# A change to a kernel

A Trainium2 kernel in Tile for eight cores. Each change is traced through the code before it is run; then its result is given, and at the end why.

## The inputs

From the reference program:

~~~python
D_MODEL = 2048
BATCH = 1
SEQ = 256
DEPTH = 1
D_FF = 5632
POOL_WINDOWS = (2, 4, 8, 16)
POOL_GROUPS = 4
POOL_GROUP_DIM = 256
POOL_WIDTH = POOL_GROUPS * POOL_GROUP_DIM
N_HEADS = 16
N_KV_GROUPS = 4
HEADS_PER_GROUP = N_HEADS // N_KV_GROUPS
HEAD_DIM = 128
Q_WIDTH = N_HEADS * HEAD_DIM
KV_WIDTH = N_KV_GROUPS * HEAD_DIM
CMP_BLOCK = 32
CMP_STRIDE = 16
CMP_HIDDEN = 256
SEL_BLOCK = 64
SEL_TOPK = 16
WINDOW = 512
NSA_Q_BLOCK = 64
N_NSA_BRANCHES = 3
FORCE_BONUS = 1000.0
IN_WIDTH = POOL_WIDTH + Q_WIDTH + 6 * KV_WIDTH + N_NSA_BRANCHES * N_HEADS + 2 * D_MODEL
RMS_EPS = 1e-6
kernel_name = 'hybrid_pool_nsa_macaron_block'
_drawn_inputs = setup_float32
def setup_float32(seed: int = 0) -> dict:
    key = jax.random.key(0)
    k = jax.random.split(key, 23)
    L = DEPTH
    f32 = jnp.float32
    def w(kk, shape, fan_in):
        return jax.random.normal(kk, shape, f32) * (fan_in ** -0.5)
    def gain(kk, shape):
        return 1.0 + 0.02 * jax.random.normal(kk, shape, f32)
    return {
        'x': jax.random.normal(k[0], (BATCH, SEQ, D_MODEL), f32),
        'ffn1_norm': gain(k[1], (L, D_MODEL)),
        'ffn1_w_gate': w(k[2], (L, D_MODEL, D_FF), D_MODEL),
        'ffn1_w_up': w(k[3], (L, D_MODEL, D_FF), D_MODEL),
        'ffn1_w_down': w(k[4], (L, D_FF, D_MODEL), D_FF),
        'mix_norm': gain(k[5], (L, D_MODEL)),
        'w_in': w(k[6], (L, D_MODEL, IN_WIDTH), D_MODEL),
        'pool_w': w(k[7], (L, POOL_GROUPS, POOL_GROUP_DIM, POOL_GROUP_DIM), POOL_GROUP_DIM),
        'pool_scale': gain(k[8], (L, POOL_WIDTH)),
        'cmp_pe_k': 0.1 * jax.random.normal(k[9], (L, CMP_BLOCK, HEAD_DIM), f32),
        'cmp_pe_v': 0.1 * jax.random.normal(k[10], (L, CMP_BLOCK, HEAD_DIM), f32),
        'cmp_k_w1': w(k[11], (L, CMP_BLOCK * HEAD_DIM, CMP_HIDDEN), CMP_BLOCK * HEAD_DIM),
        'cmp_k_w2': w(k[12], (L, CMP_HIDDEN, HEAD_DIM), CMP_HIDDEN),
        'cmp_v_w1': w(k[13], (L, CMP_BLOCK * HEAD_DIM, CMP_HIDDEN), CMP_BLOCK * HEAD_DIM),
        'cmp_v_w2': w(k[14], (L, CMP_HIDDEN, HEAD_DIM), CMP_HIDDEN),
        'w_pool_up': w(k[15], (L, POOL_WIDTH, D_MODEL), POOL_WIDTH),
        'w_nsa_up': w(k[16], (L, Q_WIDTH, D_MODEL), Q_WIDTH),
        'w_out': w(k[17], (L, D_MODEL, D_MODEL), D_MODEL),
        'ffn2_norm': gain(k[18], (L, D_MODEL)),
        'ffn2_w_gate': w(k[19], (L, D_MODEL, D_FF), D_MODEL),
        'ffn2_w_up': w(k[20], (L, D_MODEL, D_FF), D_MODEL),
        'ffn2_w_down': w(k[21], (L, D_FF, D_MODEL), D_FF),
        'final_norm': gain(k[22], (D_MODEL,)),
    }
def setup_float32(seed=0):
    import zlib
    import numpy as np
    out = dict(_drawn_inputs(seed))
    spreads = {}
    factors = {'ffn1_norm': 6.281,
     'mix_norm': 5.638,
     'pool_scale': 20.992,
     'cmp_pe_k': 111.962,
     'cmp_pe_v': 109.109,
     'ffn2_norm': 24.939,
     'final_norm': 22.712}
    for name, (base, spread) in spreads.items():
        noise = np.random.default_rng([zlib.crc32(name.encode()), seed]).standard_normal(out[name].shape)
        drawn = base * np.exp(spread * noise) if base else spread * noise
        out[name] = __import__('jax').numpy.asarray(drawn.astype(out[name].dtype))
    for name, factor in factors.items():
        out[name] = (out[name] * factor).astype(out[name].dtype)
    return out
def setup_inputs():
    return {k: jnp.asarray(v).astype(jnp.bfloat16) for k, v in setup_float32(0).items()}
~~~

## The kernel

This version passes the check below. Parts that the changes do not touch are left out, as marked.

~~~python
import ml_dtypes
import numpy as np
from concourse import bass, mybir
from concourse.replica_groups import get_cc_xor_peer_info
BF = mybir.dt.bfloat16
F32 = mybir.dt.float32
ALU = mybir.AluOpType
AF = mybir.ActivationFunctionType
AX = mybir.AxisListType
ET = mybir.EngineType
D = 2048
KT = 16
FF = 704
NEG = -1e30
SCALE = 128 ** -0.5
EPS = 1e-6
WINS = (2, 4, 8, 16)
def input_shard_spec():
    r = ("core_a", "core_b", "hbm")
    return {
        "ffn1_w_gate": (None, None, r),
        "ffn1_w_up": (None, None, r),
# ... lines 23 to 39 left out
def _tables():
# ... lines 41 to 52 left out
    for w in WINS:
        cnt = np.minimum(t + 1, w)
        m = ((t[:, None] <= t[None, :]) & (t[:, None] > t[None, :] - w)) / cnt[None, :]
        m = m - np.eye(256)
        pools.append(np.concatenate([m[:128, :128], m[:128, 128:], m[128:, 128:]], axis=1))
    return const.astype(ml_dtypes.bfloat16), np.stack(pools).astype(ml_dtypes.bfloat16)
def kernel(tc, ins, outs):
    nc = tc.nc
    V, S, P, T = nc.vector, nc.scalar, nc.gpsimd, nc.tensor
# ... lines 62 to 69 left out
    with contextlib.ExitStack() as st:
# ... lines 71 to 75 left out
        def sb(shape, dt, name, tag=None):
            return sp.tile(shape, dt, name=name, tag=tag or name)
        def bank(name, dt=F32):
            return pp.tile([128, 512 if dt == F32 else 1024], dt, name=name, tag="ps")
        def small(name, dt=F32):
            return pq.tile([128, 512 if dt == F32 else 1024], dt, name=name, tag="sm")
        def mm(o, l, r, start, stop):
            return T.matmul(o, l, r, start=start, stop=stop, skip_group_check=True)
        H = (0, 1)
        bufA = [sb([128, 8, 260], BF, f"bufA_{h}") for h in H]
# ... lines 86 to 89 left out
        def view(t, n):
            v = t[:].rearrange("p r f -> p (r f)")[:, :8 * n]
            return v.rearrange("p (r f) -> p r f", r=8)
# ... lines 93 to 105 left out
        def after(i, j):
            tc.add_manual_dep(
                i.ins, j.ins.name,
                mybir.DependencyInfo(mybir.DependencyClass.Sync, mybir.DependencyReason.DATA),
                reason="load order",
            )
        named = {}
        def load(dst, src, label=None):
            i = nc.sync.dma_start(out=dst, in_=src)
            if label:
                named[label] = i
            size = 1
            for n in dst.shape:
                size *= n
            cost = max(size * 2 / 330e3, 0.36)
            room, j = 5.0 - cost, len(loads)
            while j and loads[j - 1][1] <= room:
                j -= 1
                room -= loads[j][1]
            if j:
                after(i, loads[j - 1][0])
            loads.append((i, cost))
            return i
        const = sb([128, 417], BF, "const")
        xt = sb([128, 2, D], BF, "xt")
        g1r = sb([128, 128], BF, "g1r")
        P.memset(g1r[:], 0.0)
        nc.scalar.dma_start(out=const[:], in_=const_d[:, :])
        nc.scalar.dma_start(out=g1r[:KT], in_=ins["ffn1_norm"][0].rearrange("(k p) -> k p", p=128))
        xv = ins["x"][0].rearrange("(h p) d -> p h d", p=128)
        def load_x(c):
            load(xt[:, :, 512 * c:512 * c + 512], xv[:, :, 512 * c:512 * c + 512])
        def load_gu(wg, wu, nm, tags, between=None):
            tiles = []
            for c in range(4):
                t = wp.tile([128, 4, 2 * FF], BF, name=f"{nm}_{c}", tag=tags[c])
                for a in range(2):
                    if between and (c, a) != (3, 1):
                        between(2 * c + a)
                    r = slice(512 * c + 256 * a, 512 * c + 256 * a + 256)
                    if between and c + a == 0:
                        for k in range(2):
                            load(t[:, k, :FF], wg[0, 128 * k:128 * k + 128, :])
                            load(t[:, k, FF:], wu[0, 128 * k:128 * k + 128, :])
                        continue
                    load(t[:, 2 * a:2 * a + 2, :FF], wg[0, r, :].rearrange("(k p) n -> p k n", p=128), f"{nm}{4 * c + 2 * a}")
                    load(t[:, 2 * a:2 * a + 2, FF:], wu[0, r, :].rearrange("(k p) n -> p k n", p=128), f"{nm}{4 * c + 2 * a + 1}")
                tiles.append(t)
            return tiles
        wdl = wp.tile([128, D], BF, name="wdl", tag="wdl")
        def load_down(wd, nm, tags):
            tiles = []
            for c in range(3):
                t = wp.tile([128, 2 if c < 2 else 1, D], BF, name=f"{nm}_{c}", tag=tags[c])
                for a in range(2):
                    r = 256 * c + 128 * a
                    n = 128 if r < 640 else 64
                    v = t[:, a] if r < 640 else wdl[:]
                    load(v[:n, :1024], wd[0, r:r + n, :1024], f"{nm}{4 * c + 2 * a}")
                    load(v[:n, 1024:], wd[0, r:r + n, 1024:], f"{nm}{4 * c + 2 * a + 1}")
                    tiles.append(v)
            return tiles
        gu1 = load_gu(ins["ffn1_w_gate"], ins["ffn1_w_up"], "gu1", ["ga", "gb", "gc", "gd"], lambda i: load_x({0: 0, 2: 1, 3: 2, 5: 3}[i]) if i in (0, 2, 3, 5) else None)
        xs = sb([128, 2, 256], BF, "xs", tag="kvs_0")
        wd1 = load_down(ins["ffn1_w_down"], "wd1", ["wd_0", "wd_1", "wd_2"])
        gm = sb([128, 2], BF, "gm")
        g2 = sb([128, 2], BF, "g2")
        psc = sb([128, 1], BF, "psc")
        gfin = sb([128, 256], BF, "gfin")
        pek = sb([128, 2, 128], BF, "pek")
        P.memset(pek[:], 0.0)
        pmat = sb([128, 384], BF, "pmat")
        w1 = wp.tile([128, KT, 512], BF, name="w1", tag="w1")
        wtm = wp.tile([128, KT, 262], BF, name="wtm", tag="wtm")
        wtg = sb([128, KT, 48], BF, "wtg")
        w2 = [wp.tile([128, KT, 256], BF, name=f"w2_{i}", tag=("ga", "gb")[i]) for i in range(2)]
        win = ins["w_in"][0]
        def load_in(dst, c0, off, n, kk, label=None):
            src = win[512 * kk:512 * kk + 512, bass.ds(off, n)] if not isinstance(off, int) else \
                win[512 * kk:512 * kk + 512, off:off + n]
            load(dst[:, 4 * kk:4 * kk + 4, c0:c0 + n], src.rearrange("(k p) n -> p k n", p=128), label)
        quad, lane = pid // 4, pid % 4
        off_a = 3072 + 512 * (lane + lane // 3) + 256 * quad
        off_b = 256 * lane + 4096 * (lane // 2) + 768 * (lane // 3) + 256 * quad + 256 * ((pid % 6) // 4)
        for k in range(4):
            load_in(w1, 256, off_a, 256, k, f"w1{k}")
        for k in range(4):
            load_in(w1, 0, 1024 + 256 * pid, 256, k, f"w1{4 + k}")
        cw1 = wp.tile([128, 2, 4, 256], BF, name="cw1", tag="cw1")
        cw2 = wp.tile([128, 2, 2, 128], BF, name="cw2", tag="cw2")
        pw = wp.tile([128, 2, 128], BF, name="pw", tag="pw")
        wpu = wp.tile([128, 8, 256], BF, name="wpu", tag="wd_2")
        wnu = wp.tile([128, KT, 256], BF, name="wnu", tag="wd_0")
        wo = wp.tile([128, KT, 256], BF, name="wo", tag="wd_1")
        def load_w2(i):
            for k in range(4):
                load_in(w2[i], 0, 6192 + 2048 * i + 256 * pid, 256, k, f"w2{i}{k}")
        def load_quarter(t, nm, a):
            load(t[:, 4 * a:4 * a + 4], ins[nm][0, 512 * a:512 * a + 512].rearrange("(k p) n -> p k n", p=128), f"{nm}{a}")
        for k in range(4):
            load_in(wtm, 0, off_b, 256, k, f"wtm{k}")
        gsrc = win[:, 6144:6192].rearrange("(k p) n -> p k n", p=128)
        for k in H:
            load(wtg[:, 8 * k:8 * k + 8], gsrc[:, 8 * k:8 * k + 8], f"wtg{k}")
        load_w2(0)
        for i, nm in enumerate(("k", "v")):
            load(cw1[:, i], ins[f"cmp_{nm}_w1"][0].rearrange("(k p) n -> p k n", p=128), f"cw1{i}")
        for i, nm in enumerate(("k", "v")):
            load(cw2[:, i], ins[f"cmp_{nm}_w2"][0].rearrange("(k p) n -> p k n", p=128), f"cw2{i}")
        load(pw[:], ins["pool_w"][0, 0].rearrange("(k p) n -> p k n", p=128))
        load_w2(1)
        for a in range(2):
            load(wpu[:, 4 * a:4 * a + 4], ins["w_pool_up"][0, 512 * a:512 * a + 512].rearrange("(k p) n -> p k n", p=128), f"wpu{a}")
        for a in range(4):
            load_quarter(wnu, "w_nsa_up", a)
        for a in range(4):
            load_quarter(wo, "w_out", a)
        gu2 = load_gu(ins["ffn2_w_gate"], ins["ffn2_w_up"], "gu2", ["w1", "gc", "gd", "ga"])
        ident = const[:, 0:128]
        maskb = const[:, 128:384]
# ... lines 226 to 231 left out
        for _ in range(7):
            mm(wps[:], zz[:, :128], zz[:], True, True)
        identf = sb([128, 128], F32, "identf")
        V.tensor_copy(out=identf[:], in_=ident)
# ... lines 236 to 239 left out
        def tofloat(src, n, name):
            t = sb([128, n], F32, name)
            V.tensor_copy(out=t[:], in_=src)
            return t
# ... lines 244 to 251 left out
        def done_sem():
            if not unread:
                unread.append(next(sems))
            return unread[0]
        def bcast(dst, src, **kw):
            s = next(sems)
            done = done_sem()
            inc = cc.remote_dma_broadcast_einops(dst.bitcast(F32), src.bitcast(F32), remote_sem=s, local_sem=done, **kw)
            cc.wait_inc(s, inc, acquire=[dst])
            unread.append(src)
        def sources_read():
            done, srcs = unread[0], unread[1:]
            inc = P.remote_dma_broadcast_local_sem_inc * len(srcs) + 16 * (len(sent) // 2)
            srcs += sent
            sent.clear()
            cc.wait_inc(done, inc, acquire_for_writing=srcs, block_collective=True)
            unread.clear()
        mark = sb([128, 128], BF, "mark")
        def release(label):
            after(named[label], P.memset(mark[:], 0.0))
        def allgather(dst, src):
            bcast(dst, src, repeat="R p f -> S p R f")
        def alltoall(dst, src):
            bcast(dst, src, rearrange="R p S f -> S p R f")
        def quad_exchange(h):
# ... lines 277 to 279 left out
            for arm in tc.SwitchCoreId([ET.Pool], n=128):
# ... lines 281 to 301 left out
                cc.remote_dma_fused(out_, local_sem=done)
            cc.wait_inc(s, 16, acquire=[dst[:], kcr[h][:]])
            sent.append(src[:])
            sent.append(kvp[h][:])
        def rms_cols(ssq, name):
            b = sb([128, 1], F32, name + "_b")
            P.tensor_tensor(out=b[:], in0=ssq, in1=mhalf[:], op=ALU.pow)
            return b
        def rms_bcast(rstd, dst, name):
            dg = sb([128, 128], F32, name + "_dg")
            V.tensor_scalar(out=dg[:], in0=identf[:], scalar1=rstd[:, 0:1], scalar2=None, op0=ALU.mult)
            ps = small(name + "_ps")
            T.matmul(ps[:, :128], onesf[:], dg[:], start=True, stop=True)
            V.tensor_copy(out=dst, in_=ps[:, :128])
        def bc(ap, n, w):
            return ap.unsqueeze(1).to_broadcast([128, n, w])
        def joint(tiles, nm):
            t = wp.tile([128, KT, 128], BF, name=nm, tag="joint")
            def part(k0, n, eng):
                eng(
                    out=t[:, k0:k0 + n, :].rearrange("p k (a c) -> p k a c", a=2),
                    in_=tiles[k0 // 4][:, k0 % 4:k0 % 4 + n].rearrange("p k (a c) -> p k a c", a=2)[:, :, :, 640:704],
                )
            return t, part
        def wcol(tiles, k, i):
            kind, j = i
            if kind == "x":
                return j[:, k, :]
            t = tiles[k // 4][:, k % 4, :]
            if kind == "g":
                return t[:, 128 * j:128 * j + 128]
            return t[:, FF + 128 * j:FF + 128 * j + 128]
# ... lines 334 to 341 left out
        S.activation(out=warm[:], in_=warm[:], func=AF.Silu)
# ... lines 343 to 374 left out
        def xsquare(c):
            for h in H:
                S.activation(out=junk[:], in_=xt[:, h, 512 * c:512 * c + 512], func=AF.Square, scale=D ** -0.5, accum_out=ssx[:, h, c:c + 1])
        order1 = [0, 1, 2, 3, 4, 5]
        banks = {i: bank(f"f1_{i}") for i in order1}
        def f1mm(i, k):
            b = banks[i]
            if i < 5:
                mm(b[:, :256], wcol(gu1, k, ("g", i)), xT[:, k, :], k == 0, k == KT - 1)
                mm(b[:, 256:], wcol(gu1, k, ("u", i)), xT[:, k, :], False, k == KT - 1)
            else:
                mm(b[:, :256], wcol(gu1, k, ("x", jt1)), xT[:, k, :], k == 0, k == KT - 1)
        gsi = {}
        def f1scale(i):
            gs = sb([128, 2, 256], BF, f"gs1_{i}", tag=f"gs1_{i % 2}")
            si = sb([128, 256], BF, f"si1_{i}", tag=f"si1_{i % 2}")
            gsi[i] = gs, si
            if i < 5:
                V.tensor_tensor(out=gs[:], in0=banks[i][:].rearrange("p (a b) -> p a b", a=2), in1=bc(rbc1[:], 2, 256), op=ALU.mult)
                S.activation(out=si[:], in_=gs[:, 0, :], func=AF.Silu)
            else:
                V.tensor_tensor(out=gs[:64, 0, :], in0=banks[i][:64, :256], in1=rbc1[:64], op=ALU.mult)
                S.activation(out=si[:64], in_=gs[:64, 0, :], func=AF.Silu)
                V.tensor_tensor(out=gs[:64, 1, :], in0=banks[i][64:128, :256], in1=rbc1[64:128], op=ALU.mult)
        def f1prod(i):
            gs, si = gsi[i]
            n = 128 if i < 5 else 64
            V.tensor_tensor(out=hid1[:n, i, :], in0=gs[:n, 1, :], in1=si[:n], op=ALU.mult)
# ... lines 403 to 417 left out
        V.tensor_reduce(out=ssq[:], in_=ssx[:], axis=AX.X, op=ALU.add)
        rbc1 = sb([128, 256], F32, "rbc1", tag="pps_0")
        rxa = sb([128, 2], F32, "rxa")
        V.tensor_scalar(out=rxa[:], in0=ssq[:], scalar1=EPS, scalar2=None, op0=ALU.add)
# ... lines 422 to 442 left out
        V.tensor_copy(out=xs[:], in_=xt[:, :, bass.ds(256 * vpid, 256)])
# ... lines 444 to 446 left out
        yp1 = sb([128, 2, KT, 128], BF, "yp1", tag="xT")
        def d1mm(ps, j, m, k, h, first, last):
            mm(ps[:, 128 * j:128 * j + 128], wd1[k][:, 128 * m:128 * m + 128], hid1[:, k, 128 * h:128 * h + 128], first, last)
        def d1evict(h, b, ps, eng):
            eng(out=yp1[:, h, 4 * b:4 * b + 4, :].rearrange("p a b -> p (a b)"), in_=ps[:])
        pay0 = []
        def down1(h):
            todo = range(4)
            if h == 0:
                ps2 = [bank(f"d1_0{b}") for b in range(3)]
                for ks in (order1[:4], order1[4:]):
                    for b in range(3):
                        for j in range(4):
                            for k in ks:
                                d1mm(ps2[b], j, 4 * b + j, k, 0, j == 0 and k == order1[0], k == order1[5])
                        if ks[-1] == order1[5]:
                            d1evict(0, b, ps2[b], S.copy if b % 2 == 0 else V.tensor_copy)
                todo = range(3, 4)
            for b in todo:
                if h == 1 and b == 1:
                    resid_x()
                ps = bank(f"d1_{h}{b}")
                for j in range(4):
                    if (b, j) == (3, 2):
                        V.tensor_copy(out=yp1[:, h, 12:14, :].rearrange("p a b -> p (a b)"), in_=ps[:, :256])
                        ps = bank(f"d1_{h}4")
                    if h == 1 and (b, j) == (1, 3):
                        pay0.append(resid1_pe(0))
                    if h == 1 and (b, j) == (2, 1):
                        share_b(pay0[0], hr1[0], "sh1_0")
                        release("wtm3")
                    for k in order1:
                        d1mm(ps, j, 4 * b + j, k, h, k == order1[0], k == order1[5])
                if b == 3:
                    S.copy(out=yp1[:, h, 14:16, :].rearrange("p a b -> p (a b)"), in_=ps[:, 256:])
                else:
                    d1evict(h, b, ps, V.tensor_copy if h == 0 and b % 2 == 1 else S.copy)
        def send1(h):
            alltoall(rs1[h], yp1[:, h].rearrange("p (s m) f -> p s (m f)", s=8))
        def sum8(src, name):
            a = sb([128, 4, 256], BF, name + "_a", tag="sum_a")
            V.tensor_tensor(out=a[:], in0=src[:, 0:4, :], in1=src[:, 4:8, :], op=ALU.add)
            b = sb([128, 2, 256], F32, name + "_b", tag="sum_b")
            V.tensor_tensor(out=b[:], in0=a[:, 0:2, :], in1=a[:, 2:4, :], op=ALU.add)
            c = sb([128, 256], F32, name + "_c", tag="sum_c")
            V.tensor_tensor(out=c[:], in0=b[:, 0, :], in1=b[:, 1, :], op=ALU.add)
            return c
        def share_a(hT, gf, name):
            pay = sb([128, 258], BF, name + "_pay")
            sq = sb([128, 2, 128], BF, name + "_sq")
            S.activation(out=sq[:], in_=hT[:], func=AF.Square)
            for m in range(2):
                V.tensor_scalar(out=pay[:, 128 * m:128 * m + 128], in0=hT[:, m, :], scalar1=gf[:, m:m + 1], scalar2=None, op0=ALU.mult)
            return pay, sq
        def share_b(ps_, dst, name):
            pay, sq = ps_
            ps = small(name + "_ss")
            for m in range(2):
                mm(ps[:, 0:1], sq[:, m, :], mean, m == 0, m == 1)
            V.tensor_scalar(out=pay[:, 256:258].bitcast(F32), in0=ps[:, 0:1], scalar1=EPS / 8, scalar2=None, op0=ALU.add)
            allgather(dst, pay[:])
        h1T = [sb([128, 2, 128], F32, f"h1T_{h}") for h in H]
        h2T = [sb([128, 2, 128], F32, f"h2T_{h}") for h in H]
        def resid1(h):
            c = sum8(rs1[h], f"s1_{h}")
            V.scalar_tensor_tensor(out=h1T[h][:], in0=c[:].rearrange("p (a b) -> p a b", a=2), scalar=0.5, in1=xrT[:, :, 128 * h:128 * h + 128], op0=ALU.mult, op1=ALU.add)
            return share_a(h1T[h], gmf, f"sh1_{h}")
        def resid1_pe(h):
            ps = small(f"s1_{h}")
            o = ps[:, :256]
            for r in range(8):
                mm(o, halfi[:], rs1[h][:, r, :], r == 0, False)
            mm(o.rearrange("p (a b) -> p a b", a=2), ident, xrT[:, :, 128 * h:128 * h + 128], False, True)
            v = o.rearrange("p (a b) -> p a b", a=2)
            r = share_a(v, gmf, f"sh1_{h}")
            S.copy(out=h1T[h][:], in_=v)
            return r
        def norm_q(src, name):
            q = sb([128, 1], F32, name + "_q")
            V.tensor_reduce(out=q[:], in_=src.bitcast(F32)[:, :, 128:129].rearrange("p r o -> p o r"), axis=AX.X, op=ALU.add)
            return rms_cols(q[:], name)
        def norm_a(src, name):
            return norm_d(norm_q(src, name), name)
        def norm_d(rt, name):
            dg = sb([128, 128], F32, name + "_dg")
            V.tensor_scalar(out=dg[:], in0=identf[:], scalar1=rt[:, 0:1], scalar2=None, op0=ALU.mult)
            return rt, dg
        def norm_b(ra, name):
            rt, dg = ra
            rb = sb([128, 128], F32, name + "_bc")
            ps = small(name + "_ps")
            T.matmul(ps[:, :128], onesf[:], dg[:], start=True, stop=True)
            S.copy(out=rb[:], in_=ps[:, :128])
            return rt, rb
        def kslice(t, k):
            return t[:, k // 2, 128 * (k % 2):128 * (k % 2) + 128]
        down1(0)
        send1(0)
        release("w17")
        xrT = sb([128, 2, 256], BF, "xrT", tag="tg_1")
        def resid_x():
            psx = small("xrp", BF)
            for m in range(2):
                for h in H:
                    T.transpose(psx[:, 256 * m + 128 * h:256 * m + 128 * h + 128], xs[:, h, 128 * m:128 * m + 128], ident)
            V.tensor_copy(out=xrT[:].rearrange("p a b -> p (a b)"), in_=psx[:, :512])
        down1(1)
        send1(1)
        release("wtg1")
        wd2 = load_down(ins["ffn2_w_down"], "wd2", ["wtm", "gb", "wd_2"])
        S.activation(out=warm[:], in_=warm[:], func=AF.Exp)
        nrm1 = [None, None]
        qT = [sb([128, 2, 128], BF, f"qT_{h}") for h in H]
        kvs = [sb([128, 512], BF, f"kvs_{h}") for h in H]
        kvp = [sb([128, 4, 64], BF, f"kvp_{h}") for h in H]
        gsel = [sb([128, 3, 2], F32, f"gsel_{h}") for h in H]
        tg = [sb([128, 512], BF, f"tg_{h}") for h in H]
        pj1bank = {}
        def pj1(h, ms=(2, 3, 0, 1), k0=0, k1=KT):
            if ms[0] == 2:
                pj1bank[h] = bank(f"pj1_{h}")
            ps = pj1bank[h]
            for m in ms:
                for k in range(k0, k1):
                    mm(ps[:, 128 * m:128 * m + 128], w1[:, k, 128 * m:128 * m + 128], kslice(hr1[h], k), k == 0, k == KT - 1)
            return ps
        def pj1_out(h, ps):
            rt, rb = nrm1[h]
            p3 = ps[:].rearrange("p (a b) -> p a b", a=4)
            V.tensor_tensor(out=kvs[h][:, 0:256].rearrange("p (a b) -> p a b", a=2), in0=p3[:, 2:4], in1=bc(rb[:], 2, 128), op=ALU.mult)
        def pj1_kvp(h, ps):
            rt, rb = nrm1[h]
            p3 = ps[:].rearrange("p (a b) -> p a b", a=4)
            for g in range(2):
                V.tensor_tensor(
                    out=kvp[h][:, :, 32 * g:32 * g + 32].rearrange("p k (c q) -> p k c q", q=4),
                    in0=p3[:, 2 + g].rearrange("p (c k q) -> p k c q", c=8, k=4),
                    in1=rb[:].rearrange("p (c k q) -> p k c q", c=8, k=4), op=ALU.mult)
        def pj1_q(h, ps):
            rt, rb = nrm1[h]
            p3 = ps[:].rearrange("p (a b) -> p a b", a=4)
            V.tensor_tensor(out=qT[h][:], in0=p3[:, 0:2], in1=bc(rb[:], 2, 128), op=ALU.mult)
        pjtbank = {}
        def pjt_mm(h, k0, k1):
            if k0 == 0:
                pjtbank[h] = bank(f"pjt_{h}")
            for k in range(k0, k1):
                mm(pjtbank[h][:, :262], kslice(hr1[h], k), wtm[:, k, :], k == 0, k == KT - 1)
        def pjt_out(h):
            rt, rb = nrm1[h]
            ps2 = pjtbank[h]
            S.activation(out=kvs[h][:, 256:512], in_=ps2[:, 0:256], func=AF.Copy, scale=rt[:, 0:1])
            quad_exchange(h)
        def gates(h):
            rt, rb = nrm1[h]
            ps2 = pjtbank[h]
            rh = sb([128, 1], F32, f"rth_{h}")
            V.tensor_scalar(out=rh[:], in0=rt[:], scalar1=0.5, scalar2=None, op0=ALU.mult)
            gt = sb([128, 6], F32, f"gt_{h}")
            S.activation(out=gt[:], in_=ps2[:, 256:262], func=AF.Tanh, scale=rh[:, 0:1])
            V.tensor_scalar(out=gsel[h][:], in0=gt[:].rearrange("p (b n) -> p b n", b=3), scalar1=0.5, scalar2=0.5, op0=ALU.mult, op1=ALU.add)
        pj2bank = {}
        def pj2(h, m, k0=0, k1=KT):
            a = m // 2
            if m % 2 == 0 and k0 == 0:
                pj2bank[h, a] = bank(f"pj2_{h}{a}")
            ps = pj2bank[h, a]
            for k in range(k0, k1):
                mm(ps[:, 128 * (m % 2):128 * (m % 2) + 128], w2[a][:, k, 128 * (m % 2):128 * (m % 2) + 128], kslice(hr1[h], k), k == 0, k == KT - 1)
        def pj2_out(h, a):
            rt, rb = nrm1[h]
            gl = sb([128, 2, 128], F32, f"gl_{h}{a}", tag=f"gs1_{a}")
            V.tensor_tensor(out=gl[:], in0=pj2bank[h, a][:, :256].rearrange("p (a b) -> p a b", a=2), in1=bc(rb[:], 2, 128), op=ALU.mult)
            S.activation(out=tg[h][:, 256 * a:256 * a + 256], in_=gl[:].rearrange("p a b -> p (a b)"), func=AF.Tanh, scale=0.5)
        att = [{}, {}]
        HX = sb([128, 4, 16], F32, "HX")
        HB = sb([128, 4, 128], BF, "HB")
# ... lines 624 to 629 left out
        def cmp1(h):
            cmp1_x(h)
            cmp1_mm(h)
        def cmp1_x(h):
            cx = att[h]["cx"] = sb([128, 2, 32, 4], BF, f"cx_{h}", tag="cx")
            for i in range(2):
                V.tensor_tensor(out=cx[:, i], in0=kcr[h][:, i].rearrange("p a (c q) -> p (a c) q", q=4), in1=bc(peT[:, i, :], 32, 4), op=ALU.add)
# ... lines 637 to 650 left out
        def poolmix(h):
            ps = small(f"pm_{h}")
            for j in range(2):
                o = ps[:, 128 * j:128 * j + 128]
                if h == 0:
                    mm(o, kvr[0][:, 4 + j], pmat[:, 0:128], True, True)
                else:
                    mm(o, kvr[0][:, 4 + j], pmat[:, 128:256], True, False)
                    mm(o, kvr[1][:, 4 + j], pmat[:, 256:384], False, True)
            pl = sb([128, 2, 128], BF, f"pl_{h}")
            S.copy(out=pl[:].rearrange("p a b -> p (a b)"), in_=ps[:, :256])
            return pl
        def poolmix_b(h, pl):
            ps2 = small(f"pa_{h}")
            for j in range(2):
                mm(ps2[:, :128], pw[:, j, :], pl[:, j, :], j == 0, j == 1)
            S.activation(out=ppay[h][:], in_=ps2[:, :128], func=AF.Copy, scale=pscf[:, 0:1])
            allgather(plr[h][:], ppay[h][:])
# ... lines 669 to 684 left out
        def cmp2hb(h):
            th, lo, n = att[h]["hb"]
            V.scalar_tensor_tensor(out=HB[:, :, lo:n], in0=th[:, :, lo:n], scalar=1.0, in1=HX[:, :, lo:n], op0=ALU.add, op1=ALU.mult)
        def cmp2b(h, n):
            ps = small(f"c2_{h}")
            for m in range(2):
                mm(ps[:, 0:n], cw2[:, 0, m, :], HB[:, m, 0:n], m == 0, m == 1)
            for m in range(2):
                mm(ps[:, 128:256], HB[:, 2 + m, :], cw2[:, 1, m, :], m == 0, m == 1)
            kc = sb([128, 16], BF, f"kc_{h}")
            vc = sb([128, 128], BF, f"vc_{h}")
            S.activation(out=kc[:, 0:n], in_=ps[:, 0:n], func=AF.Copy, scale=0.5)
            S.activation(out=vc[:], in_=ps[:, 128:256], func=AF.Copy, scale=0.5)
            return n, kc, vc
# ... lines 699 to 720 left out
        def attn_mx(h, b, sv):
            o = att[h]["mx"][:] if h == 0 else att[h]["mx"][:, 2 * b:2 * b + 2]
            V.tensor_reduce(out=o, in_=sv, axis=AX.X, op=ALU.max)
        def exps(h, views, mx, pr, nm, js=None, st=None):
            n = len(views)
            if st is None:
                nb = sb([128, n], F32, f"nb{nm}_{h}")
                V.tensor_scalar(out=nb[:], in0=mx[:], scalar1=-1e29, scalar2=-SCALE, op0=ALU.max, op1=ALU.mult)
                st = nb, sb([128, n], F32, f"sm{nm}_{h}")
            nb, sm = st
            for j in js or range(n):
                S.activation(out=pr[j], in_=views[j], func=AF.Exp, bias=nb[:, j:j + 1], scale=SCALE, accum_out=sm[:, j:j + 1])
            return st if js and js[0] == 0 else sm
        def coef(h, sm, g, nm, n):
            cf = sb([128, n], F32, f"cf{nm}_{h}")
            V.tensor_scalar(out=cf[:], in0=sm[:], scalar1=1e-30, scalar2=None, op0=ALU.max)
            V.reciprocal(out=cf[:], in_=cf[:])
            dg = sb([128, n, 128], BF, f"dg{nm}_{h}", tag=f"dg{nm}")
            if n == 2:
                for j in range(n):
                    V.tensor_scalar(out=dg[:, j, :], in0=ident, scalar1=cf[:, j:j + 1], scalar2=g[:, j:j + 1], op0=ALU.mult, op1=ALU.mult)
                return dg
            V.tensor_tensor(out=cf[:], in0=cf[:], in1=g, op=ALU.mult)
            return cf, dg
        def diag(cd):
            cf, dg = cd
            for j in range(4):
                if j < 2:
                    V.tensor_scalar(out=dg[:, j, :], in0=ident, scalar1=cf[:, j:j + 1], scalar2=None, op0=ALU.mult)
                else:
                    S.activation(out=dg[:, j, :], in_=ident, func=AF.Copy, scale=cf[:, j:j + 1])
            return dg
        def attn_e(h, js=None):
            a = att[h]
            w = 128 * (h + 1)
            if not js or js[0] == 0:
                a["pr"] = sb([128, 4, w], BF, f"pr_{h}", tag="pr")
            a["sm"] = exps(h, a["sview"], a["mx"], [a["pr"][:, j, :] for j in range(4)], "s", js, a.get("sm"))
        def attn_e2(h):
            a = att[h]
            a["cd"] = coef(h, a["sm"], gsel[h][:, 1:3].rearrange("p a b -> p (a b)"), "s", 4)
        def attn_c1(h):
            a = att[h]
            a["n"], a["kc"], a["vc"] = cmp2b(h, a["c2n"])
        def attn_c(h):
            a = att[h]
            n, kc = a["n"], a["kc"]
            cb = small(f"scc_{h}")
            c2 = cb[:, :2 * n].rearrange("p (a b) -> p a b", a=2)
            for e in range(2):
                mm(c2[:, e], qT[h][:, e, :], kc[:, 0:n], e == 0, False)
            mm(c2, ident, bc(maskc[h][:, 0:n], 2, n), False, True)
            mx = sb([128, 2], F32, f"mxc_{h}")
            V.tensor_reduce(out=mx[:], in_=c2, axis=AX.X, op=ALU.max)
            a["c2"] = c2, mx
        def attn_ce(h):
            a = att[h]
            n = a["n"]
            c2, mx = a["c2"]
            pc = a["pc"] = pcs[h]
            a["smc"] = exps(h, [c2[:, e] for e in range(2)], mx, [pc[:, e, 0:n] for e in range(2)], "c")
        def attn_c2(h):
            a = att[h]
            a["dgc"] = coef(h, a["smc"], gsel[h][:, 0], "c", 2)
        def attn_p(h):
            a = att[h]
            nk = h + 1
            pr, dg = a["pr"], a["dg"]
            a["pt"] = sb([128, 4 * nk, 128], BF, f"pt_{h}", tag="sum_a")
            a["ptb"] = []
            for b in range(nk):
                ps = bank(f"pt_{h}{b}")
                for j in range(4):
                    mm(ps[:, 128 * j:128 * j + 128], pr[:, j, 128 * b:128 * b + 128], dg[:, j, :], j == 0, True)
                a["ptb"].append(ps)
        def attn_pe(h, b, eng):
            a = att[h]
            eng(out=a["pt"][:, 4 * b:4 * b + 4, :].rearrange("p a b -> p (a b)"), in_=a["ptb"][b][:])
        def attn_pc(h):
            a = att[h]
            n = a["n"]
            ps = small(f"ptc_{h}")
            for e in range(2):
                mm(ps[:, 128 * e:128 * e + 128], a["pc"][:, e, :], a["dgc"][:, e, :], e == 0, True)
            pct = a["pct"] = sb([128, 256], BF, f"pct_{h}")
            S.copy(out=pct[:], in_=ps[:, :256])
        def attn_o(h):
            nk = h + 1
            po = att[h]["po"] = bank(f"po_{h}")
            for e in range(2):
                for b in range(2):
                    for kb in range(nk):
                        mm(po[:, 128 * e:128 * e + 128], kvr[kb][:, 2 + b], att[h]["pt"][:, 4 * kb + 2 * b + e, :], e + b + kb == 0, False)
        def attn_oc(h):
            a = att[h]
            n, po = a["n"], a["po"]
            for e in range(2):
                mm(po[:, 128 * e:128 * e + 128], a["vc"][:], a["pct"][:, 128 * e:128 * e + 128], False, True)
            V.tensor_copy(out=bpay[h][:], in_=po[:, :256])
            allgather(brc[h], bpay[h][:])
        upbank = {}
        def up(h):
            up_a(h)
            up_a_out(h)
            up_b(h)
            up_out(h)
        def up_a(h):
            ps = bank(f"upa_{h}")
            for j in range(2):
                for r in range(8):
                    mm(ps[:, 128 * j:128 * j + 128], wpu[:, r, 128 * j:128 * j + 128], plr[h][:, r, :], r == 0, r == 7)
            upbank[h] = [ps]
            att[h]["upa"] = ps
        def up_a_out(h):
            t = sb([128, 2, 256], F32, f"mg_{h}", tag="sum_b")
            V.scalar_tensor_tensor(out=t[:, 0], in0=tg[h][:, 0:256], scalar=1.0, in1=att[h]["upa"][:, :256], op0=ALU.add, op1=ALU.mult)
            att[h]["mg"] = t
        def up_b(h, k0=0, k1=KT):
            if k0 == 0:
                upbank[h] = [bank(f"up_{h}")]
            ps = upbank[h][0]
            for j in range(2):
                for k in range(k0, k1):
                    mm(ps[:, 128 * j:128 * j + 128], wnu[:, k, 128 * j:128 * j + 128], kslice(brc[h], k), k == 0 and (j == 0 or k1 == KT), k == KT - 1)
        def up_out(h):
            up_out_a(h)
            up_out_b(h)
        def up_out_a(h):
            ps, t = upbank[h][0], att[h]["mg"]
            V.scalar_tensor_tensor(out=t[:, 1], in0=tg[h][:, 256:512], scalar=1.0, in1=ps[:, :256], op0=ALU.add, op1=ALU.mult)
        def up_out_b(h):
            t = att[h]["mg"]
            mp = sb([128, 256], BF, f"mp_{h}")
            (V if h else P).tensor_tensor(out=mp[:], in0=t[:, 0], in1=t[:, 1], op=ALU.add)
            allgather(mrc[h], mp[:])
        h2tok = [sb([128, 256], F32, f"h2tok_{h}") for h in H]
        def wout_mm(h, ps, j0, j1):
            if ps is None:
                ps = bank(f"wo_{h}")
            for j, k in [(j, k) for j in range(2) for k in range(KT)][j0:j1]:
                mm(ps[:, 128 * j:128 * j + 128], wo[:, k, 128 * j:128 * j + 128], kslice(mrc[h], k), k == 0, k == KT - 1)
            return ps
        def wout_fin(h, ps):
            V.scalar_tensor_tensor(out=h2T[h][:], in0=ps[:, :256].rearrange("p (a b) -> p a b", a=2), scalar=0.5, in1=h1T[h][:], op0=ALU.mult, op1=ALU.add)
            return share_a(h2T[h], g2f, f"sh2_{h}")
        def wout(h):
            return wout_fin(h, wout_mm(h, None, 0, 32))
        def wout_tok(h):
            pt = small(f"h2t_{h}")
            for j in range(2):
                T.transpose(pt[:, 128 * j:128 * j + 128], h2T[h][:, j, :], identf[:])
            S.copy(out=h2tok[h][:], in_=pt[:, :256])
        hid2 = [hid1[:, :, 128 * h:128 * h + 128] for h in H]
        jt2, jpart2 = joint(gu2, "jt2")
        nrm2 = [None, None]
        def ffn2_part(h, b, ps, k0, k1):
            if b < 2:
                tl = [("g", 2 * b), ("g", 2 * b + 1), ("u", 2 * b), ("u", 2 * b + 1)]
            else:
                tl = [("x", jt2), ("g", 4), ("u", 4)]
            for m, i in enumerate(tl):
                for k in range(k0, k1):
                    first = k == 0 and (m == 0 or k1 == KT)
                    mm(ps[:, 128 * m:128 * m + 128], wcol(gu2, k, i), kslice(hr2[h], k), first, k == KT - 1)
        def ffn2_mm(h, b):
            ps = bank(f"f2_{h}{b}")
            ffn2_part(h, b, ps, 0, KT)
            return ps
        def ffn2_out(h, b, ps):
            rt, rb = nrm2[h]
            if True:
                gs = sb([128, 4, 128], BF, f"gs2_{h}{b}", tag=f"gs1_{b}")
                si = sb([128, 2, 128], BF, f"si2_{h}{b}", tag=f"si2_{b}")
                p3 = ps[:].rearrange("p (a b) -> p a b", a=4)
                if b < 2:
                    V.tensor_tensor(out=gs[:], in0=p3, in1=bc(rb[:], 4, 128), op=ALU.mult)
                    S.activation(out=si[:], in_=gs[:, 0:2, :], func=AF.Silu)
                    V.tensor_tensor(out=hid2[h][:, 2 * b:2 * b + 2, :], in0=gs[:, 2:4, :], in1=si[:], op=ALU.mult)
                else:
                    V.tensor_tensor(out=gs[:, 0:2], in0=p3[:, 1:3], in1=bc(rb[:], 2, 128), op=ALU.mult)
                    S.activation(out=si[:, 0, :], in_=gs[:, 0, :], func=AF.Silu)
                    V.tensor_tensor(out=hid2[h][:, 4, :], in0=gs[:, 1, :], in1=si[:, 0, :], op=ALU.mult)
                    V.tensor_tensor(out=gs[:64, 2, :], in0=p3[:64, 0, :], in1=rb[:64], op=ALU.mult)
                    V.tensor_tensor(out=gs[:64, 3, :], in0=p3[64:128, 0, :], in1=rb[64:128], op=ALU.mult)
                    S.activation(out=si[:64, 1, :], in_=gs[:64, 2, :], func=AF.Silu)
                    V.tensor_tensor(out=hid2[h][:64, 5, :], in0=gs[:64, 3, :], in1=si[:64, 1, :], op=ALU.mult)
        yp2 = sb([128, 2, D], BF, "yp2", tag="xT")
        order2 = [0, 1, 2, 3, 4, 5]
        PC = ((0, 128), (128, 64), (192, 64))
        rs2f = bufB[1][:].rearrange("p r f -> p (r f)")
        rs2p = [rs2f[:, 8 * o:8 * o + 8 * n].rearrange("p (r f) -> p r f", r=8) for o, n in PC]
        def down2(h):
            y = yp2[:, h]
            pss = [bank(f"d2_{h}{b}") for b in range(5)]
            yv = [y[:, 8 * o:8 * o + 8 * n].rearrange("p (s f) -> p s f", s=8) for o, n in PC]
            blk = [(b, 0, 8) for b in range(3)] + [(3, 0, 6), (3, 6, 8)]
            def go(i, ks):
                b, s0, s1 = blk[i]
                o = pss[i][:, 64 * s0:64 * s1]
                for k in ks:
                    if h == 0:
                        w = wd2[k][:, 512 * b + 64 * s0:512 * b + 64 * s1]
                        mm(o, hid2[h][:, k, :], w, k == order2[0], k == order2[5])
                    else:
                        w = wd2[k].rearrange("p (s a f) -> p s a f", s=8, a=4)[:, s0:s1, b, :]
                        mm(o.rearrange("p (s f) -> p s f", f=64), hid2[h][:, k, :], w, k == order2[0], k == order2[5])
            def ev(i):
                b, s0, s1 = blk[i]
                eng = S.copy if i in (h, 2, 4) else V.tensor_copy
                o = pss[i][:, 64 * s0:64 * s1]
                if h == 0:
                    eng(out=y[:, 512 * b + 64 * s0:512 * b + 64 * s1], in_=o)
                else:
                    dst = yv[0][:, :, 64 * b:64 * b + 64] if b < 2 else yv[b - 1][:, s0:s1]
                    eng(out=dst, in_=o.rearrange("p (s f) -> p s f", f=64))
            for i in (0, 1):
                go(i, order2[:4])
            if h == 0:
                go(2, order2[:4])
            for i in (0, 1):
                go(i, order2[4:])
                ev(i)
            if h == 1:
                S.activation(out=warm2[:], in_=warm2[:], func=AF.Sqrt)
                alltoall(rs2p[0], yv[0])
            go(2, order2[4:] if h == 0 else order2)
            ev(2)
            if h == 1:
                alltoall(rs2p[1], yv[1])
            for i in (3, 4):
                go(i, order2)
                ev(i)
            if h == 1:
                alltoall(rs2p[2], yv[2])
            else:
                alltoall(rs2[h], y.rearrange("p (s f) -> p s f", s=8))
        fcat = sb([128, 8, 192], BF, "fcat", tag="hid1")
        def final_tail():
            jk = sb([128, 128], BF, "fj_1")
            pay = [sb([128, n + 8 * (i == 2)], BF, f"fp_1{i}") for i, (o, n) in enumerate(PC)]
            V.memset(pay[2][:, 70:72].bitcast(F32), EPS / 8)
            pss = [small("s2_10"), small("s2_11"), bank("s2_12")]
            for i, (o, n) in enumerate(PC):
                mm(pss[i][:, :n], identf[:], h2tok[1][:, o:o + n], True, False)
                for r in range(8):
                    mm(pss[i][:, :n], halfi[:], rs2p[i][:, r, :], False, r == 7)
                acc = pay[2][:, 64 + 2 * i:66 + 2 * i].bitcast(F32)
                if i == 2:
                    S.activation(out=jk[:, :n], in_=pss[i][:, :n], func=AF.Square, scale=D ** -0.5, accum_out=acc)
                V.tensor_tensor(out=pay[i][:, :n], in0=pss[i][:, :n], in1=gfin[:, o:o + n], op=ALU.mult)
                if i < 2:
                    allgather(frc1[i], pay[i][:])
                    S.activation(out=jk[:, :n], in_=pss[i][:, :n], func=AF.Square, scale=D ** -0.5, accum_out=acc)
            allgather(frc1[2], pay[2][:])
            for i, (o, n) in enumerate(PC[:2]):
                V.tensor_copy(out=fcat[:, :, o:o + n], in_=frc1[i])
        obt = sb([128, 2, 8, 256], BF, "obt", tag="xt")
        def final():
            h = 0
            c = sum8(rs2[h], f"s2_{h}")
            h3 = sb([128, 256], F32, f"h3_{h}", tag=f"h1T_{h}")
            V.scalar_tensor_tensor(out=h3[:], in0=c[:], scalar=0.5, in1=h2tok[h][:], op0=ALU.mult, op1=ALU.add)
            pay = sb([128, 260], BF, f"fp_{h}")
            V.memset(pay[:, 258:260].bitcast(F32), EPS / 8)
            jk = sb([128, 256], BF, f"fj_{h}")
            S.activation(out=jk[:], in_=h3[:], func=AF.Square, scale=D ** -0.5, accum_out=pay[:, 256:258].bitcast(F32))
            V.tensor_tensor(out=pay[:, 0:256], in0=h3[:], in1=gfin[:], op=ALU.mult)
            allgather(frc0, pay[:])
        def final_q(h):
            q = sb([128, 1], F32, f"fq_{h}")
            parts = [(frc0, 0, 256)] if h == 0 else [(fcat, 0, 192), (frc1[2], 192, 64)]
            t, o, n = parts[-1]
            V.tensor_reduce(out=q[:], in_=t.bitcast(F32)[:, :, n // 2:n // 2 + 2 + 2 * h], axis=AX.XY, op=ALU.add)
            if h == 0:
                rt = rms_cols(q[:], f"fr_{h}")
            else:
                rt = sb([128, 1], F32, "fr_1")
                S.activation(out=rt[:], in_=q[:], func=AF.Sqrt)
                V.reciprocal(out=rt[:], in_=rt[:])
            return rt
        def final_out(h, rt):
# ... lines 1002 to 1004 left out
            def store(q, r0, r1):
                q.dma_start(out=rows[:, r0:r1], in_=ob[:, r0:r1])
            def scale(eng, r0, r1):
                for t, o, n in parts:
                    eng.tensor_scalar(out=ob[:, r0:r1, o:o + n], in0=t[:, r0:r1, 0:n], scalar1=rt[:, 0:1], scalar2=None, op0=ALU.mult)
            for t, o, n in parts:
                S.activation(out=ob[:, 6:8, o:o + n], in_=t[:, 6:8, 0:n], func=AF.Copy, scale=rt[:, 0:1])
# ... lines 1012 to 1025 left out
        def nrm1a(h):
            nrm1[h] = norm_a(hr1[h], f"n1_{h}")
        def nrm1b(h):
            nrm1[h] = norm_b(nrm1[h], f"n1_{h}")
        nrm1a(0)
        P.tensor_copy(
            out=wtm[:, :, 256:262].rearrange("p k (b n) -> p k b n", b=3),
            in_=wtg[:].rearrange("p k (b n) -> p k b n", b=3)[:, :, :, bass.ds(2 * ppid, 2)])
        pay1 = resid1(1)
# ... lines 1035 to 1048 left out
        for i in range(2):
            T.matmul(pps_[:, 4 * i:4 * i + 4], pek[:, i, :], ident[:, :4], start=True, stop=True)
        V.tensor_copy(out=peT[:].rearrange("p a b -> p (a b)"), in_=pps_[:, :8])
        nrm1a(1)
# ... lines 1053 to 1100 left out
        def fill(n):
            for m, k in todo[:n]:
                pj2(1, m, k, k + 1)
            del todo[:n]
# ... lines 1105 to 1145 left out
        S.activation(out=warm[:], in_=warm[:], func=AF.Silu)
# ... lines 1147 to 1203 left out
~~~

## The check

Each version is built for the chip and then run in the instruction-level simulator with its race detector on. The run must end, and the outputs must be finite and agree with the reference within bounds. A version can fail by a data race, a semaphore race, a deadlock, NaN or inf, wrong values, a read of memory that it has not written, or a refusal by the build. The simulator fills memory that was never written with NaN and refuses most reads of bytes that still belong to an earlier tile. Tile gives a tile its slot at its first write; tiles of one tag take their slots in the order in which the code first writes them, while other ready work may be reordered; a deadlock over slots is found when the kernel is built. The race detector takes semaphore waits and drains, with what follows from them, as order. Queue order serves between TensorE's matmuls and transposes, except in the row-tile case below; on another engine it does not order a compute instruction's write after an earlier compute instruction's read, whatever the distance. It also counts as data races, when nothing orders them, two engines on one PSUM bank and 32-partition quadrant, reads included; two matmuls from different row tiles of one tiling mode into one bank and quadrant; and two Pool instructions in which different Q7 cores both read or both write the same 16 partitions, the cores being counted from each operand's start partition. A wait on an engine's compute instruction covers its earlier compute instructions. Most reads of SBUF or PSUM bytes last written under another tensor's name are refused, padding included.

## Change 1, to the kernel above

~~~diff
--- before.py
+++ after.py
@@ -153,7 +153,7 @@
                 tiles.append(t)
             return tiles
         wdl = wp.tile([128, D], BF, name="wdl", tag="wdl")
-        def load_down(wd, nm, tags):
+        def load_down(wd, nm, tags, split=False):
             tiles = []
             for c in range(3):
                 t = wp.tile([128, 2 if c < 2 else 1, D], BF, name=f"{nm}_{c}", tag=tags[c])
@@ -162,7 +162,7 @@
                     n = 128 if r < 640 else 64
                     v = t[:, a] if r < 640 else wdl[:]
                     load(v[:n, :1024], wd[0, r:r + n, :1024], f"{nm}{4 * c + 2 * a}")
-                    load(v[:n, 1024:], wd[0, r:r + n, 1024:], f"{nm}{4 * c + 2 * a + 1}")
+                    load(wdl[64:128, :1024] if split and n == 64 else v[:n, 1024:], wd[0, r:r + n, 1024:], f"{nm}{4 * c + 2 * a + 1}")
                     tiles.append(v)
             return tiles
         gu1 = load_gu(ins["ffn1_w_gate"], ins["ffn1_w_up"], "gu1", ["ga", "gb", "gc", "gd"], lambda i: load_x({0: 0, 2: 1, 3: 2, 5: 3}[i]) if i in (0, 2, 3, 5) else None)
@@ -553,7 +553,7 @@
         down1(1)
         send1(1)
         release("wtg1")
-        wd2 = load_down(ins["ffn2_w_down"], "wd2", ["wtm", "gb", "wd_2"])
+        wd2 = load_down(ins["ffn2_w_down"], "wd2", ["wtm", "gb", "wd_2"], split=True)
         S.activation(out=warm[:], in_=warm[:], func=AF.Exp)
         nrm1 = [None, None]
         qT = [sb([128, 2, 128], BF, f"qT_{h}") for h in H]
@@ -903,7 +903,8 @@
                     V.tensor_tensor(out=gs[:64, 2, :], in0=p3[:64, 0, :], in1=rb[:64], op=ALU.mult)
                     V.tensor_tensor(out=gs[:64, 3, :], in0=p3[64:128, 0, :], in1=rb[64:128], op=ALU.mult)
                     S.activation(out=si[:64, 1, :], in_=gs[:64, 2, :], func=AF.Silu)
-                    V.tensor_tensor(out=hid2[h][:64, 5, :], in0=gs[:64, 3, :], in1=si[:64, 1, :], op=ALU.mult)
+                    for r in (0, 64):
+                        V.tensor_tensor(out=hid2[h][r:r + 64, 5, :], in0=gs[:64, 3, :], in1=si[:64, 1, :], op=ALU.mult)
         yp2 = sb([128, 2, D], BF, "yp2", tag="xT")
         order2 = [0, 1, 2, 3, 4, 5]
         PC = ((0, 128), (128, 64), (192, 64))
@@ -918,12 +919,39 @@
                 b, s0, s1 = blk[i]
                 o = pss[i][:, 64 * s0:64 * s1]
                 for k in ks:
+                    first, last = k == order2[0] and i < 2 + (h == 0), k == 4 and i > 1 + (h == 0)
                     if h == 0:
                         w = wd2[k][:, 512 * b + 64 * s0:512 * b + 64 * s1]
-                        mm(o, hid2[h][:, k, :], w, k == order2[0], k == order2[5])
+                        mm(o, hid2[h][:, k, :], w, first, last)
                     else:
                         w = wd2[k].rearrange("p (s a f) -> p s a f", s=8, a=4)[:, s0:s1, b, :]
-                        mm(o.rearrange("p (s f) -> p s f", f=64), hid2[h][:, k, :], w, k == order2[0], k == order2[5])
+                        mm(o.rearrange("p (s f) -> p s f", f=64), hid2[h][:, k, :], w, first, last)
+            def half(r, i, c, b, s0, s1, first):
+                p = slice(64 * r, 64 * r + 64)
+                o = pss[i][:, 64 * c:64 * (c + s1 - s0)]
+                if h == 0:
+                    c0 = 512 * b + 64 * s0 - 1024 * r
+                    mm(o, hid2[h][p, 5, :], wdl[p, c0:c0 + 64 * (s1 - s0)], first, i < 2 + (h == 0))
+                else:
+                    w = wdl[p, :1024].rearrange("p (s a f) -> p s a f", s=4, a=4)[:, s0 - 4 * r:s1 - 4 * r, b, :]
+                    mm(o.rearrange("p (s f) -> p s f", f=64), hid2[h][p, 5, :], w, first, i < 2)
+            def halves():
+                if h == 0:
+                    half(0, 0, 0, 0, 0, 8, False)
+                    half(1, 2, 0, 2, 0, 8, False)
+                    half(0, 1, 0, 1, 0, 8, False)
+                    half(1, 3, 0, 3, 0, 6, True)
+                    half(1, 4, 0, 3, 6, 8, True)
+                    return
+                half(0, 0, 0, 0, 0, 4, False)
+                half(1, 1, 4, 1, 4, 8, False)
+                half(0, 1, 0, 1, 0, 4, False)
+                half(1, 0, 4, 0, 4, 8, False)
+                half(0, 2, 0, 2, 0, 4, True)
+                half(1, 3, 4, 3, 4, 6, True)
+                half(1, 4, 0, 3, 6, 8, True)
+                half(0, 3, 0, 3, 0, 4, False)
+                half(1, 2, 4, 2, 4, 8, False)
             def ev(i):
                 b, s0, s1 = blk[i]
                 eng = S.copy if i in (h, 2, 4) else V.tensor_copy
@@ -933,22 +961,22 @@
                 else:
                     dst = yv[0][:, :, 64 * b:64 * b + 64] if b < 2 else yv[b - 1][:, s0:s1]
                     eng(out=dst, in_=o.rearrange("p (s f) -> p s f", f=64))
+            for ks in (range(4), range(4, 5)):
+                for i in range(3 if h == 0 else 2):
+                    go(i, ks)
+            halves()
+            if h == 0:
+                ev(2)
             for i in (0, 1):
-                go(i, order2[:4])
-            if h == 0:
-                go(2, order2[:4])
-            for i in (0, 1):
-                go(i, order2[4:])
                 ev(i)
             if h == 1:
                 S.activation(out=warm2[:], in_=warm2[:], func=AF.Sqrt)
                 alltoall(rs2p[0], yv[0])
-            go(2, order2[4:] if h == 0 else order2)
-            ev(2)
-            if h == 1:
+                go(2, range(5))
+                ev(2)
                 alltoall(rs2p[1], yv[1])
             for i in (3, 4):
-                go(i, order2)
+                go(i, range(5))
                 ev(i)
             if h == 1:
                 alltoall(rs2p[2], yv[2])
~~~

### Trace

1. The hunks, in order.
 - `load_down` gains `split`. With it, the last chunk's second load goes to `wdl[64:128, :1024]` instead of `wdl[:64, 1024:]`.
 - The `wd2` call passes `split=True`.
 - `ffn2_out` writes `hid2[h][r:r + 64, 5, :]` for r = 0 and 64.
 - `go` gets new `first` and `last` flags.
 - `half` and `halves` are new: K = 64 matmuls for chunk 5 on rows 0-63 and rows 64-127, into `pss[0..4]`.
 - The body of `down2` is reordered: `go` covers chunks 0 to 4 only, `halves()` covers chunk 5, and evictions come later.

2. The load. At c = 2, a = 1, r = 640 and n = 64, so the source is `wd[0, 640:704, 1024:]`, shape [64, 1024]. The destination `wdl[64:128, :1024]` has the same shape, and `load` computes the same cost. Rows 0-63 hold output columns 0-1023 and rows 64-127 hold columns 1024-2047. What remains in `wdl[:64, 1024:]` is FFN1 data. Is it read again? `go` now stops at k = 4, and `half` indexes `wdl[p, c0:...]` or `wdl[p, :1024]`. For h = 0: b = 0 gives c0 = 0; b = 1 gives 512; r = 1 with b = 2 gives 1024 - 1024 = 0; b = 3 gives 512, and with s0 = 6 gives 512 + 384 = 896, ending at 1024. All are in range. `down1` reads the old `wdl` rows; this is the same tile object, so the write after that read is tracked.

3. The second `hid2` write. Inputs are `gs[:64, 3]` and `si[:64, 1]`, both starting at partition 0; the output starts at 64 for r = 64. Both inputs share a quadrant, so the two-input quadrant hazard does not arise. `down1(1)` reads `hid1[:, 5, 128:256]` earlier, and this write touches tracked bytes of the same tile. Chunk 5's hidden values therefore exist in both row halves before `halves()` reads them.

4. The h = 0 flags. Banks 0 to 2 get chunks 0-3, then chunk 4, with `first` true at k = 0 only. `half` adds with `first` False. Banks 3 and 4 are started by `half(1, 3, 0, 3, 0, 6, True)` and `half(1, 4, 0, 3, 6, 8, True)`; later `go(3, range(5))` and `go(4, range(5))` have `first` False because i < 3 fails. Does bank 3 add up? `half` writes columns 0:384, and `go(3)` uses `pss[3][:, 0:384]`. The ranges match, and the bits are set there.

5. Bank 4, same test. `half` computes `o = pss[i][:, 64 * c:64 * (c + s1 - s0)]` with c = 0, s0 = 6, s1 = 8, hence columns 0:128. `go(4)` and `ev(4)` use `pss[i][:, 64 * s0:64 * s1]`, hence columns 384:512. The two do not overlap. The `half` start clears the bits of the whole bank, so `go(4)` at k = 0 overwrites columns 384:512 and then accumulates k = 1..4. Chunk 5's share is left in columns 0:128, which nothing evicts. The result is finite, and the final 128 of the 2048 down-projection columns miss 64 of each core's 704 hidden rows, about 9% of their terms. The same call, `half(1, 4, 0, 3, 6, 8, True)`, stands in the h = 1 list. This is a value fault; its size against the bound is not printed.

6. h = 0 row tiles. The slice `64 * r` puts r = 0 on array rows 0-63 and r = 1 on rows 64-127, two row tiles of the 64-row mode. The calls in order are (r, bank) = (0, 0), (1, 2), (0, 1), (1, 3), (1, 4). Does any bank receive both r values? None does, so no cross-row-tile pair exists at h = 0. The neighbouring `go` matmuls contract over all 128 rows, another tiling mode.

7. h = 1 row tiles. The calls are (0, 0), (1, 1), (0, 1), (1, 0), (0, 2), (1, 3), (1, 4), (0, 3), (1, 2). Bank 1 gets r = 1 and, as the very next instruction, r = 0:
 `half(1, 1, 4, 1, 4, 8, False)` writes `pss[1][:, 256:512]`;
 `half(0, 1, 0, 1, 0, 4, False)` writes `pss[1][:, 0:256]`.
 Both outputs cover 128 partitions (the 128 tokens of the half), so they share every quadrant of that bank. The columns are disjoint, but that does not help: the Trainium skill's PSUM page says different row tiles may not access one bank at the same time and that software must order them, and it records collision errors for two TensorE writes of different row tiles of one mode.

8. Is anything ordering that pair? A TensorE wait between them would need a dependence through another engine. The second matmul reads `hid2[1][0:64, 5]` and `wdl[0:64, :1024]`, produced by VectorE and the load, neither of which waits on the first matmul. `pss[1]` is not evicted until `ev(1)`, after `halves()`. Tile gives two TensorE instructions queue order only, and that does not serve across row tiles. The pair has no semaphore. Banks 0, 2 and 3 also receive both r values: for example (0, 0) and (1, 0), with bank 1's pair between them, and still no wait. The spacing of these calls offers only distance.

9. Flags at h = 1. Bank 2 starts with `half(0, 2, 0, 2, 0, 4, True)`, columns 0:256, and `half(1, 2, 4, 2, 4, 8, False)` overwrites columns 256:512 on clear bits. Bank 3 starts with columns 256:384, then columns 0:256. In intended order these sums are right. The weight view `(s a f)` with s = 4, a = 4, f = 64 covers 1024 columns, and s1 - 4r stays at most 4.

10. Slots. `pss[3]` and `pss[4]` are now first written before `ev(0)` and `ev(1)`, so five `ps` banks are open together. First-write order stays 0, 1, 2, 3, 4 in both halves. `order1` names six `ps` banks for FFN1, but the pool size and the lines that interleave `ffn2_part` with `down2(0)` are left out, so a full slot count cannot be formed. No printed line shows a cycle.

11. Evictions and sends. `ev(2)`, then `ev(0)` and `ev(1)`, all follow `halves()`; these reads depend on the matmuls and are tracked. `alltoall(rs2p[0], yv[0])` follows `ev(0)` and `ev(1)`, which fill `yv[0]`. `rs2p[1]` follows `ev(2)`. The semaphore sequence in `bcast` is called in the same order as before.

12. Weighing. Two faults stand. The bank-4 columns give finite wrong values that would show only when outputs are compared. The h = 1 halves put both row tiles of one mode into banks 0 to 3 with no wait; the detector should stop there during the run, at the bank 1 pair, on every schedule that keeps TensorE's written order. The forecast is a data race in PSUM, met before the values can be judged.

Verdict before the run: it fails with a data race (chance of passing: 3 in 100).

### Result

The version failed with a data race.

~~~text
concourse.bass_interp.WorkerRaceCondition: Worker process crashed during simulation: 1 (exit code 1), 2 (exit code 1), 3 (exit code 1), 4 (exit code 1), 5 (exit code 1), 8 (exit code 1)
Worker 1 raised bass_rust.PsumBankConflict: PSUM bank conflict (core 0): PE WRITE(d2_11_2499) and the earlier PE WRITE(d2_11_2499) both use PSUM bank 1, partitions 0-31, and nothing orders them: the earlier instruction is PE instruction #2765 and engine PE is only synchronized with PE instructions through #2741. PSUM collision: two Tensor Engine matmuls from different row tiles (stationary operands at SBUF partitions 64 and 0, tiling mode 64x128) write the same PSUM bank quadrant (partitions 0-127 and 0-127) without ordering. The PE array runs different row tiles of one tiling mode concurrentl [cut]
Prior Instruction I-2514 :  PE Matmult out=[dt.float32@d2_11_2499_set+256:[[512, 128], [1, 256]]] in=[dt.bfloat16@wdl_133_set+131136:[[2048, 64], [256, 4], [1, 64]], dt.bfloat16@hid1_267_set+99712:[[1536, 64], [1, 128]]] start_tensor_calc=False stop_tensor_calc=True tile_size=(64, 128) tile_position=(64, 0) ldweights=False  layer=timed_kernel
Current Instruction I-2515 :  PE Matmult out=[dt.float32@d2_11_2499_set:[[512, 128], [1, 256]]] in=[dt.bfloat16@wdl_133_set+64:[[2048, 64], [256, 4], [1, 64]], dt.bfloat16@hid1_267_set+1408:[[1536, 64], [1, 128]]] start_tensor_calc=False stop_tensor_calc=True tile_size=(64, 128) tile_position=(0, 0) ldweights=False  update:S[PE_88]+=13 layer=timed_kernel
Prior Instruction Traceback:
File "kernel.py", line 1227, in kernel
down2(1)
File "kernel.py", line 967, in down2
halves()
File "kernel.py", line 947, in halves
half(1, 1, 4, 1, 4, 8, False)
File "kernel.py", line 937, in
~~~

## Trying a fix

Steps 7 and 8 found this race. Worker 1, core 0: `half(1, 1, 4, 1, 4, 8, False)` and then `half(0, 1, 0, 1, 0, 4, False)` write `d2_11`, bank 1, from SBUF partitions 64 and 0 in mode 64x128. Step 5's misplaced bank 4 columns are mended too.

~~~diff
--- before.py
+++ after.py
@@ -913,6 +913,23 @@
         def down2(h):
             y = yp2[:, h]
-            pss = [bank(f"d2_{h}{b}") for b in range(5)]
+            pss = [bank(f"d2_{h}{b}") for b in range(5 + h)]
             yv = [y[:, 8 * o:8 * o + 8 * n].rearrange("p (s f) -> p s f", s=8) for o, n in PC]
+            if h == 1:
+                for j, (c, n) in enumerate(PC):
+                    out = [pss[2 * j + r][:, :4 * n].rearrange("p (s f) -> p s f", s=4) for r in H]
+                    for r in H:
+                        for k in range(5):
+                            w = wd2[k].rearrange("p (s f) -> p s f", s=8)[:, 4 * r:4 * r + 4, c:c + n]
+                            mm(out[r], hid2[h][:, k, :], w, k == 0, False)
+                    for r in H:
+                        p = slice(64 * r, 64 * r + 64)
+                        w = wdl[p, :1024].rearrange("p (s f) -> p s f", s=4)[:, :, c:c + n]
+                        mm(out[r], hid2[h][p, 5, :], w, False, True)
+                    for r in H:
+                        (S.copy if r else V.tensor_copy)(out=yv[j][:, 4 * r:4 * r + 4], in_=out[r])
+                    if j == 0:
+                        S.activation(out=warm2[:], in_=warm2[:], func=AF.Sqrt)
+                    alltoall(rs2p[j], yv[j])
+                return
             blk = [(b, 0, 8) for b in range(3)] + [(3, 0, 6), (3, 6, 8)]
             def go(i, ks):
@@ -920,67 +937,33 @@
                 o = pss[i][:, 64 * s0:64 * s1]
                 for k in ks:
-                    first, last = k == order2[0] and i < 2 + (h == 0), k == 4 and i > 1 + (h == 0)
-                    if h == 0:
-                        w = wd2[k][:, 512 * b + 64 * s0:512 * b + 64 * s1]
-                        mm(o, hid2[h][:, k, :], w, first, last)
-                    else:
-                        w = wd2[k].rearrange("p (s a f) -> p s a f", s=8, a=4)[:, s0:s1, b, :]
-                        mm(o.rearrange("p (s f) -> p s f", f=64), hid2[h][:, k, :], w, first, last)
+                    w = wd2[k][:, 512 * b + 64 * s0:512 * b + 64 * s1]
+                    mm(o, hid2[h][:, k, :], w, k == order2[0] and i < 3, k == 4 and i > 2)
             def half(r, i, c, b, s0, s1, first):
                 p = slice(64 * r, 64 * r + 64)
                 o = pss[i][:, 64 * c:64 * (c + s1 - s0)]
-                if h == 0:
-                    c0 = 512 * b + 64 * s0 - 1024 * r
-                    mm(o, hid2[h][p, 5, :], wdl[p, c0:c0 + 64 * (s1 - s0)], first, i < 2 + (h == 0))
-                else:
-                    w = wdl[p, :1024].rearrange("p (s a f) -> p s a f", s=4, a=4)[:, s0 - 4 * r:s1 - 4 * r, b, :]
-                    mm(o.rearrange("p (s f) -> p s f", f=64), hid2[h][p, 5, :], w, first, i < 2)
+                c0 = 512 * b + 64 * s0 - 1024 * r
+                mm(o, hid2[h][p, 5, :], wdl[p, c0:c0 + 64 * (s1 - s0)], first, i < 3)
             def halves():
-                if h == 0:
-                    half(0, 0, 0, 0, 0, 8, False)
-                    half(1, 2, 0, 2, 0, 8, False)
-                    half(0, 1, 0, 1, 0, 8, False)
-                    half(1, 3, 0, 3, 0, 6, True)
-                    half(1, 4, 0, 3, 6, 8, True)
-                    return
-                half(0, 0, 0, 0, 0, 4, False)
-                half(1, 1, 4, 1, 4, 8, False)
-                half(0, 1, 0, 1, 0, 4, False)
-                half(1, 0, 4, 0, 4, 8, False)
-                half(0, 2, 0, 2, 0, 4, True)
-                half(1, 3, 4, 3, 4, 6, True)
-                half(1, 4, 0, 3, 6, 8, True)
-                half(0, 3, 0, 3, 0, 4, False)
-                half(1, 2, 4, 2, 4, 8, False)
+                half(0, 0, 0, 0, 0, 8, False)
+                half(1, 2, 0, 2, 0, 8, False)
+                half(0, 1, 0, 1, 0, 8, False)
+                half(1, 3, 0, 3, 0, 6, True)
+                half(1, 4, 6, 3, 6, 8, True)
             def ev(i):
                 b, s0, s1 = blk[i]
-                eng = S.copy if i in (h, 2, 4) else V.tensor_copy
+                eng = S.copy if i in (0, 2, 4) else V.tensor_copy
                 o = pss[i][:, 64 * s0:64 * s1]
-                if h == 0:
-                    eng(out=y[:, 512 * b + 64 * s0:512 * b + 64 * s1], in_=o)
-                else:
-                    dst = yv[0][:, :, 64 * b:64 * b + 64] if b < 2 else yv[b - 1][:, s0:s1]
-                    eng(out=dst, in_=o.rearrange("p (s f) -> p s f", f=64))
+                eng(out=y[:, 512 * b + 64 * s0:512 * b + 64 * s1], in_=o)
             for ks in (range(4), range(4, 5)):
-                for i in range(3 if h == 0 else 2):
+                for i in range(3):
                     go(i, ks)
             halves()
-            if h == 0:
-                ev(2)
+            ev(2)
             for i in (0, 1):
                 ev(i)
-            if h == 1:
-                S.activation(out=warm2[:], in_=warm2[:], func=AF.Sqrt)
-                alltoall(rs2p[0], yv[0])
-                go(2, range(5))
-                ev(2)
-                alltoall(rs2p[1], yv[1])
             for i in (3, 4):
                 go(i, range(5))
                 ev(i)
-            if h == 1:
-                alltoall(rs2p[2], yv[2])
-            else:
-                alltoall(rs2[h], y.rearrange("p (s f) -> p s f", s=8))
+            alltoall(rs2[h], y.rearrange("p (s f) -> p s f", s=8))
         fcat = sb([128, 8, 192], BF, "fcat", tag="hid1")
         def final_tail():
~~~

At h = 1 each piece of `PC` has one bank for destinations 0-3 and another for 4-7, so each bank meets a single 64-row tile. The h = 0 share now lands in columns 384:512 of bank 4. A sixth bank tile is new, but pairs are evicted in turn, so few need slots together. Slot reuse goes through an eviction's wait. Left-out lines and the strided views remain the main risk. Chance of passing: 86 in 100.

The patched version passed the check.

The pass confirms that the row-tile race is gone, by a cure; it was not run on a chip. At h = 1 each bank takes one row tile, and both tiles still serve chunk 5. Given up is the single `halves()` batch at h = 1: each pair's halves now come after its own `go`-like matmuls. The bank 4 hunk at h = 0 was not run alone. In the patched version the printed code shows no other place where two row tiles of one mode write one bank.

## Why change 1 failed

The deciding rule is in the Trainium skill's PSUM page: different row tiles may not access one bank at the same time, and software must order them. Before the change, `go` contracted chunk 5 over all 128 partitions, so these banks met no pair of 64-row tiles.

A chip would be harmed: the page records error 1004 at four or more fp32 columns per matmul, and here there are 256.

The trace in hindsight. The forecast was right. Steps 7 and 8 decided it, naming the exact pair and the missing wait.

Step 10's first-write order holds: at h = 0 `halves()` first writes bank 3, then 4, after banks 0 to 2, and at h = 1 it starts banks 2, 3 and 4 after 0 and 1. Step 11 gives the order "`ev(2)`, then `ev(0)` and `ev(1)`" without naming a half; it is true at h = 0 only. At h = 1 `ev(0)` and `ev(1)` come first and `ev(2)` follows `go(2, range(5))`, though all three still follow `halves()`.

Step 5's column fault at bank 4 follows from the code, but the race ended the run before any comparison, so its size against the bound stays unknown. The patched version lacks it: `half(1, 4, 6, 3, 6, 8, True)` reaches columns 384:512 at h = 0, and h = 1 no longer calls `half`. Step 10 left the slot count open on left-out lines; a deadlock over slots is found at the build, and the failing version reached simulation, so it has none.

To carry over. When matmuls contract over part of the partitions, list for each PSUM bank the row tiles that write it; writes from two row tiles of one tiling mode to one bank and quadrant need a wait or an explicit drain between them, even on disjoint columns, or each row tile its own bank.
